# A change to a kernel

A Trainium2 kernel in Tile. Each change is traced through the code before it is run; then its result is given, and at the end why.

## The inputs

From the reference program:

~~~python
D_MODEL = 1024
BATCH = 1
SEQ = 512
DEPTH = 2
N_EVEN = (DEPTH + 1) // 2
N_ODD = DEPTH // 2
GLA_HEADS = 4
GLA_DK = 64
GLA_DV = 128
GLA_GATE_RANK = 16
GLA_GATE_TAU = 16.0
GLA_CHUNK = 64
DSA_HEADS = 4
DSA_HEAD_DIM = 128
IDX_HEADS = 8
IDX_DIM = 64
DSA_TOPK = 256
POOL_WINDOWS = (2, 4, 8, 16)
POOL_GROUPS = 4
POOL_CH = 128
SB_HEADS = 4
SB_HEAD_DIM = 128
BLOCK_Q = 128
ROPE_THETA = 10000.0
NORM_EPS = 1e-6
D_FF = ((8 * D_MODEL + 3 * 256 - 1) // (3 * 256)) * 256
AB_SPLITS = (GLA_HEADS * GLA_DK, GLA_HEADS * GLA_DK, GLA_HEADS * GLA_DV, GLA_GATE_RANK,
             GLA_HEADS * GLA_DV,
             DSA_HEADS * DSA_HEAD_DIM, DSA_HEADS * DSA_HEAD_DIM, DSA_HEADS * DSA_HEAD_DIM,
             IDX_HEADS * IDX_DIM, IDX_DIM, IDX_HEADS)
AB_IN = sum(AB_SPLITS)
D_MIX_AB = GLA_HEADS * GLA_DV + DSA_HEADS * DSA_HEAD_DIM
CD_SPLITS = (POOL_GROUPS * POOL_CH, SB_HEADS * SB_HEAD_DIM, SB_HEADS * SB_HEAD_DIM,
             SB_HEADS * SB_HEAD_DIM)
~~~

The reference program's inputs, by name, type and shape:

~~~text
x: float32 [1, 512, 1024]
c: float32 [1, 1024]
positions: int32 [1, 512]
ada_w: float32 [2, 1024, 6144]
ada_b: float32 [2, 6144]
mix_norm: float32 [2, 1024]
ffn_norm: float32 [2, 1024]
ffn_w1: float32 [2, 1024, 5632]
ffn_w2: float32 [2, 2816, 1024]
ab_w_in: float32 [1, 1024, 3672]
gla_gate_up: float32 [1, 16, 256]
gla_gate_b: float32 [1, 256]
gla_out_norm: float32 [1, 128]
dsa_q_norm: float32 [1, 128]
dsa_k_norm: float32 [1, 128]
ab_w_out: float32 [1, 1024, 1024]
cd_w_in: float32 [1, 1024, 2048]
pool_w: float32 [1, 4, 128, 128]
pool_scale: float32 [1, 512]
sb_q_norm: float32 [1, 128]
sb_k_norm: float32 [1, 128]
cd_w_out: float32 [1, 1024, 1024]
~~~

## The kernel

This version passes the check below. Parts that the changes do not touch are left out, as marked.

~~~python
import math
import numpy as np
import concourse.bass as bass
import concourse.tile as tile
from concourse import mybir
from concourse._compat import with_exitstack
F32 = mybir.dt.float32
F32R = mybir.dt.float32r
BF16 = mybir.dt.bfloat16
I32 = mybir.dt.int32
AF = mybir.ActivationFunctionType
ALU = mybir.AluOpType
PSUM = bass.MemoryType.PSUM
P = 128
T = 512
D = 1024
KD = D // P
NTB = T // P
FF = 2816
NF = FF // P
# ... lines 21 to 28 left out
def _consts():
    parts = []
    def add(name, a):
        a = np.broadcast_to(np.asarray(a, np.float32), (P, np.asarray(a).shape[-1]))
        KC[name] = (sum(q.shape[1] for q in parts), a.shape[1])
        parts.append(a)
# ... lines 35 to 40 left out
    col = q[i % 32] * np.where(i % 64 < 32, -1.0, 1.0)
    add("fcol", col[:, None])
# ... lines 43 to 53 left out
_KC = _consts()
_KA = ("ident", "ones", "addmask", "topmask", "gmask", "strict", "tri")
@with_exitstack
def trunk(ctx, tc, x, c, positions, ada_w, ada_b, ffn_w1, ffn_w2, ab_w_in, gla_gate_up,
          dsa_q_norm, dsa_k_norm, ab_w_out, cd_w_in, pool_w, cd_w_out, prm, w0, kc, out):
    nc = tc.nc
    act = nc.scalar.activation
    V = nc.vector
    G = nc.gpsimd
# ... lines 63 to 69 stand in the diff
    heap = ctx.enter_context(tc.tile_pool(name="heap", bufs=HEAP))
    tiny = ctx.enter_context(tc.tile_pool(name="tiny", bufs=8))
    pp = ctx.enter_context(tc.tile_pool(name="pp", bufs=8, space=PSUM))
    ET = mybir.EngineType
    MANUAL = {ET.PE, ET.Activation, ET.DVE, ET.Pool}
    ctx.enter_context(tc.manual_schedule(engines={ET.PE}))
    uid = [0]
    def nm(s):
        uid[0] += 1
        return f"{s}_{uid[0]}"
    def slot(dt=F32, w=512, name="s"):
        return heap.tile([P, w], dt, tag="s", name=nm(name))
    def bank(name="b"):
# ... lines 83 to 88 stand in the diff
        return (wp.tile([P, w], F32R, tag="whi", name=nm("whi")),
                wp.tile([P, w], F32R, tag="wlo", name=nm("wlo")))
    lo_eng = [nc.vector]
    def split(hi, lo, src):
        act(hi, src, AF.Copy)
        lo_eng[0].tensor_tensor(lo, src, hi, op=ALU.subtract)
    def mm3(ps, ah, al, bh, bl, first, last):
        mm(ps, ah, bh, start=first, stop=False)
        mm(ps, ah, bl, start=False, stop=False)
        mm(ps, al, bh, start=False, stop=last)
    def mm3_late(ps, ops):
        n = len(ops)
        for i, (ah, al, bh, bl, w_is_a) in enumerate(ops):
            mm(ps, ah, bh, start=i == 0, stop=False)
            mm(ps, *((ah, bl) if w_is_a else (al, bh)), start=False, stop=False)
        for i, (ah, al, bh, bl, w_is_a) in enumerate(ops):
            mm(ps, *((al, bh) if w_is_a else (ah, bl)), start=False, stop=i == n - 1)
    cond = const.tile([P, 8], F32, name="cond")
    craw = const.tile([P, 8], F32, name="craw")
    nc.scalar.dma_start(craw, c[0].rearrange("(p j) -> p j", j=8))
    cond2 = const.tile([P, 16], F32, name="cond2")
    kt = const.tile([P, kc.shape[1]], F32, name="kt")
    K0 = 2 * P + 66
    nc.scalar.dma_start(kt[:, 0:K0], kc[:, 0:K0])
# ... lines 113 to 115 left out
    def K(name):
        o, w = KC[name]
        return kt[:, o:o + w]
# ... lines 119 to 121 left out
    G.memset(idle, 0.0)
    nhalf = const.tile([P, 8], F32, name="nhalf")
    G.memset(nhalf, -0.5)
    act(cond, craw, AF.Silu)
    condz = const.tile([P, 8, 32], F32, name="condz")
    G.memset(condz, 0.0)
    V.tensor_copy(condz[:, :, 0:1], cond.unsqueeze(2))
# ... lines 129 to 131 left out
    act(cond2, craw2, AF.Silu)
    xh = [[None, None] for _ in range(NTB)]
    def load_x(eng):
        for tb in range(NTB):
            for n in range(2):
                xh[tb][n] = slot(name="x")
                eng.dma_start(xh[tb][n], x[0, tb * P:(tb + 1) * P, n * 512:(n + 1) * 512])
# ... lines 139 to 149 left out
    def sincos(ang, sin_out, cos_out, shape3=None):
        w = ang.shape[-1]
        k = slot(w=w, name="rk")
        V.tensor_scalar(k, ang, 1.0 / (2 * math.pi), MAGIC, ALU.mult, ALU.add)
        yield
        V.tensor_scalar(k, k, -MAGIC, None, ALU.add)
        yield
        for cc in (C1, C2, C3):
            V.scalar_tensor_tensor(ang, k, -cc, ang, ALU.mult, ALU.add)
            yield
        V.tensor_scalar(ang, ang, LIM, -LIM, ALU.min, ALU.max)
        act(sin_out, ang, AF.Sin)
# ... lines 162 to 184 stand in the diff
            mm(ps[32 * g:32 * g + 32, :], condz[:, j, :], rows[j], start=j < 4, stop=j >= 4)
    def ada_strip(l, s, acc2, lag):
        src = ada_w[l].rearrange("(p j) n -> p j n", j=8)
# ... lines 188 to 200 stand in the diff
        ps = bank("ac")
        for k in range(8):
            mm(ps[:, k:k + 1], acc2[k // 4][:, (k % 4) * P:(k % 4 + 1) * P], ones[:, 0:1],
               start=True, stop=True)
        V.tensor_tensor(adaT[:, l, s * 8:s * 8 + 8], ps[:, 0:8],
                        prmT[:, l * 48 + s * 8:l * 48 + s * 8 + 8], op=ALU.add)
    def ada_amul(l, which):
# ... lines 208 to 254 stand in the diff
            mm(ps[:, 2 * k:2 * k + 2], acc2[k // 4][:, (k % 4) * P:(k % 4 + 1) * P], K("sel"),
               start=True, stop=True)
        at = slice(s0 * 8, s0 * 8 + 16)
        V.tensor_tensor(adaT[:, l, at].rearrange("p (v k) -> p k v", v=2),
                        ps[:, 0:16].rearrange("p (k v) -> p k v", v=2),
# ... lines 260 to 289 stand in the diff
            ps = bank("gb")
            for i in range(2):
                mm(ps, onesr, acc2[n][i], start=i == 0, stop=i == 1)
            act(g[:, n * 512:(n + 1) * 512], ps, AF.Copy)
        return g
    def rstd(dst, src, n, inv):
        G.tensor_scalar(dst, src, inv, EPS, ALU.mult, ALU.add)
        G.tensor_tensor(dst, dst, nhalf[:, 0:n], op=ALU.pow)
    def norm_tb(tb):
        ss = small(2, "ss")
        for n in range(2):
            junk = slot(BF16, name="junk")
            act(junk, xh[tb][n], AF.Square, accum_out=ss[:, n:n + 1])
        r = small(1, "r")
        G.tensor_tensor(r, ss[:, 0:1], ss[:, 1:2], op=ALU.add)
        rstd(r, r, 1, 1.0 / D)
        xn = [slot(name="xn"), slot(name="xn")]
        for n in range(2):
            V.tensor_scalar(xn[n], xh[tb][n], r, None, ALU.mult)
        return xn
    class H:
        pass
    def new_h():
# ... lines 313 to 325 stand in the diff
        lo = h.lo[k // 2][:, k % 2, t0:t0 + w]
        if hi_act:
            act(hi, h32, AF.Copy)
        else:
            V.tensor_copy(hi, h32)
        V.tensor_tensor(lo, h32, hi, op=ALU.subtract)
    def hT(h, k, a, b):
        return h.hi[k // 2][:, k % 2, a:b], h.lo[k // 2][:, k % 2, a:b]
    def load_cols(w, c0, n):
        rt = raw_tile()
        r3 = rt[:, 0:8 * n].rearrange("p (k n) -> p k n", k=8)
        nc.sync.dma_start(r3, w.rearrange("(k p) n -> p k n", p=P)[:, :, c0:c0 + n])
        return r3
    def cols_tile(r3, j):
        hi, lo = whl()
        h3 = hi.rearrange("p (k n) -> p k n", k=8)
        l3 = lo.rearrange("p (k n) -> p k n", k=8)
        split(h3, l3, r3[:, :, j * P:(j + 1) * P])
        return h3, l3
    def load_rows(w, k0, nk, c0, n):
        rt = raw_tile()
        r3 = rt[:, 0:nk * n].rearrange("p (k n) -> p k n", k=nk)
        nc.sync.dma_start(r3, w[k0 * P:(k0 + nk) * P, c0:c0 + n].rearrange("(k p) n -> p k n", p=P))
        return r3
    def f1(ps, w3, h, a, b, M=P, late=False):
        if late:
            mm3_late(ps, [(w3[0][:, k, 0:M], w3[1][:, k, 0:M]) + hT(h, k, a, b) + (True,) for k in range(KD)])
            return
        for k in range(KD):
            hh, hl = hT(h, k, a, b)
            mm3(ps, w3[0][:, k, 0:M], w3[1][:, k, 0:M], hh, hl, k == 0, k == KD - 1)
    def f1_pair(w, c0, h):
        r3 = load_cols(w, c0, 256)
        res = []
        for j in range(2):
            w3 = cols_tile(r3, j)
            ps = bank("f1")
            f1(ps, w3, h, 0, T, late=True)
            res.append(ps)
            yield ps
    def f2_weights(w, c0):
        ws = []
        for q in range(2):
            r3 = load_rows(w, 4 * q, 4, c0, 512)
            for j in range(2):
                hi, lo = whl()
                split(hi.rearrange("p (k n) -> p k n", k=2), lo.rearrange("p (k n) -> p k n", k=2),
                      r3[:, 2 * j:2 * j + 2, :])
                ws.append((hi, lo))
        return ws
    def f2_mm(ps, ws, h, tb, k0, k1):
        for k in range(k0, k1):
            hh, hl = hT(h, k, tb * P, (tb + 1) * P)
            hi, lo = ws[k // 2]
            s = slice((k % 2) * 512, (k % 2 + 1) * 512)
            mm3(ps, hh, hl, hi[:, s], lo[:, s], k == 0, k == KD - 1)
    def f2(w, c0, h, done):
        ws = f2_weights(w, c0)
        for half in range(2):
            tbs = (2 * half, 2 * half + 1)
            pss = [bank("f2") for _ in tbs]
# ... lines 387 to 406 left out
    def residual(tb, n, ps, g):
        tmp = slot(name="res")
        V.tensor_tensor(tmp, ps, g[:, n * 512:(n + 1) * 512], op=ALU.mult)
        V.tensor_tensor(xh[tb][n], xh[tb][n], tmp, op=ALU.add)
    def out_weights(w, half):
        ws = []
        for q in range(2):
            r3 = load_rows(w, 4 * half + 2 * q, 2, 0, D)
            for j in range(2):
                hi, lo = whl()
                split(hi, lo, r3[:, j, :])
                ws.append((hi, lo))
        return ws
    def out_mm(ws, mix, tb, n):
        ps = bank("op")
        for k in range(4):
            s = slice(n * 512, (n + 1) * 512)
            mh, ml = mix.at(k, tb)
            mm3(ps, mh, ml, ws[k][0][:, s], ws[k][1][:, s], k == 0, k == 3)
        return ps
    class Mix:
# ... lines 428 to 430 left out
        def put(self, i):
            if self.t[i] is None:
                self.t[i] = (slot(F32R, name="mixhi"), slot(F32R, name="mixlo"))
            return self.t[i]
        def at(self, k, tb):
            i, j = (tb, k) if self.by_tb else (k, tb)
            return tuple(q[:, j * P:(j + 1) * P] for q in self.t[i])
    def run(main, *sides, keep=()):
        live = [iter(g) for g in sides]
        for _ in main:
            live = [g for g in live if next(g, "end") != "end"]
            for g in keep:
                next(g, None)
        while live:
            live = [g for g in live if next(g, "end") != "end"]
    def delay(g, n):
        for _ in range(n):
            yield
        yield from g
    def times(g, n):
        g = iter(g)
        while True:
            for _ in range(n):
                if next(g, "end") == "end":
                    return
            yield
    def chain(*gens):
        for g in gens:
            yield from g
# ... lines 460 to 463 left out
    rows = {}
    ws0 = [None] * KD
    def st_ada(s_, n):
        src = ada_w[0].rearrange("(p j) n -> p j n", j=8)
        c0 = s_ * D + n * 512
        rows[s_, n] = []
        for q in range(2):
            if n == 0 or (s_, q) == (0, 1):
                for j in range(4 * q, 4 * q + 4):
                    r_ = slot(name="ar")
# ... lines 474 to 483 stand in the diff
        nc.sync.dma_start(wt[1], w0[k * P:(k + 1) * P, 512:624])
        ws0[k] = wt
    load_x(nc.sync)
    st_ada(1, 0)
    st_ada(0, 0)
    for k in range(4):
        st_w(k)
    st_ada(1, 1)
# ... lines 492 to 494 left out
    nc.sync.dma_start(kt[:, K0:], kc[:, K0:])
    wbank = bank("wm")
    def warm(n):
        for _ in range(n):
            mm(wbank, idle[:, 0:P], idle, start=True, stop=True)
    def st_row(s_, n):
        ps = bank("ad")
        ada_mm(ps, rows[s_, n], 0, 8)
        acc = slot(name="acc")
        act(acc, ps, AF.Copy)
        return acc
    def st_cols(n, accs):
        ps = bank("adac")
        for k in range(4):
            for s_ in range(2):
                mm(ps[:, s_ * 4 + k:s_ * 4 + k + 1], accs[s_][:, k * P:(k + 1) * P], ones[:, 0:1],
                   start=True, stop=True)
        ks = slice(4 * n, 4 * n + 4)
# ... lines 513 to 519 left out
    def st_tp(k):
        tp = bank("tp")
        for tb in range(NTB):
            st_tp1(tp, k, tb)
        return tp
    def st_h(k, tp):
        h32 = slot(name="h32")
        act(h32, tp, AF.Identity, scale=amul[:, 0, 0, k:k + 1], bias=adaT[:, 0, k:k + 1])
        hh, hl = hT(h0, k, 0, T)
        V.tensor_copy(hh, h32)
        V.tensor_tensor(hl, h32, hh, op=ALU.subtract)
    def st_w_split(k):
        wa, wb = ws0[k]
        whi, wlo = whl()
        act(whi[:, 0:512], wa, AF.Copy)
        act(whi[:, 512:624], wb, AF.Copy)
        V.tensor_tensor(wlo[:, 0:512], wa, whi[:, 0:512], op=ALU.subtract)
        V.tensor_tensor(wlo[:, 512:624], wb, whi[:, 512:624], op=ALU.subtract)
        return whi, wlo
    acc_ps = []
    def st_mm(k, w):
        whi, wlo = w
        if not acc_ps:
            acc_ps.extend(bank("ko") for _ in range(5))
        hh, hl = hT(h0, k, 0, T)
        tiles = [(acc_ps[i][0:112 if i == 4 else P], slice(i * P, 624 if i == 4 else (i + 1) * P))
                 for i in (4, 0, 1, 2, 3)]
        for ps, c in tiles:
            mm(ps, whi[:, c], hh, start=k == 0, stop=False)
            mm(ps, wlo[:, c], hh, start=False, stop=False)
        for ps, c in tiles:
# ... lines 551 to 572 left out
    for tb in range(NTB):
        for k in range(4):
            st_tp1(tps[k], k, tb)
    for _ in rot_gen():
# ... lines 577 to 623 left out
        V.tensor_tensor(t, acc_ps[i], cosT, op=ALU.mult)
        V.tensor_tensor(t, t, sq, op=ALU.add)
        iqr.append(t)
    iqs = []
    def iq_split(i):
        t = iqr[i]
        for e in range(2):
            a, b = slice(64 * e, 64 * e + 64), slice(64 - 64 * e, 128 - 64 * e)
            s2 = slot(F32R, name="iqs")
# ... lines 633 to 647 left out
        for tb in range(NTB):
# ... lines 649 to 704 left out
    def topk():
        for tb in (1, 2, 3):
            n = P * (tb + 1)
            acc = slot(w=n, name="isc")
# ... lines 709 to 723 left out
    def select():
        rounds = [(tb, r) for r in range(16) for tb in (3, 2, 1)]
        for i, (tb, r) in enumerate(rounds):
            acc = iscore[tb - 1]
# ... lines 728 to 738 left out
        for ps in f1_pair(w_ab, 256, h0):
# ... lines 740 to 745 left out
        for p, ps in enumerate(kps):
# ... lines 747 to 751 left out
        for p, ps in enumerate(f1_pair(w_ab, 0, h0)):
# ... lines 753 to 778 left out
    def head_rstd(raw, dst):
        ss = small(4, "hss")
# ... lines 781 to 834 left out
    def gla_state():
# ... lines 836 to 850 left out
        gst.append(slot(name="gst").rearrange("p (c q n) -> p c q n", c=2, q=2))
        for tb in range(NTB):
# ... lines 853 to 866 left out
            for cch in range(2):
# ... lines 868 to 870 left out
                for p in range(2):
                    dst = gst[n // 2][:, n % 2, p, :]
# ... lines 873 to 878 left out
    def gla_out():
# ... lines 880 to 889 left out
        def sB(tb):
            y = slot(name="gy")
            ss = small(4, "gss")
# ... lines 893 to 921 left out
        def sC(tb):
# ... lines 923 to 926 left out
            hi, lo = mixA.put(tb)
# ... lines 928 to 939 left out
    def dsa():
        units = [(tb, hh) for tb in range(NTB) for hh in range(4)]
        stt = {}
        def s1(u):
# ... lines 944 to 960 left out
        def s2(u):
# ... lines 962 to 970 left out
        def s3(u):
# ... lines 972 to 977 left out
            hi, lo = (q[:, hh * P:(hh + 1) * P] for q in mixB.put(tb))
# ... lines 979 to 991 left out
    ada0 = {}
    sst = small_stuff()
    for s_ in (2, 3, 4):
        ada0[s_] = []
    ad = delay(chain(*(ada_strip(0, s_, ada0[s_], 1) for s_ in (2, 3, 4))), 2)
# ... lines 997 to 1006 left out
        delay(gla_state(), 7), delay(gla_out(), 8), keep=(ad,))
    lo_eng[0] = nc.vector
    g = gatep.tile([P, D], F32, tag="g", name=nm("gate"))
    for n in range(2):
        ps = bank("gb")
        mm(ps, ones, ada0[2][n], start=True, stop=True)
        V.tensor_tensor(g[:, n * 512:(n + 1) * 512], ps, gb0[n], op=ALU.add)
    def outproj_first(w, half, mix, g):
        ws = out_weights(w, half)
        for tb in range(NTB):
            for n in range(2):
                ps = out_mm(ws, mix, tb, n)
                residual(tb, n, ps, g)
# ... lines 1020 to 1022 left out
    for i, _ in enumerate(ds_):
        next(ad, None)
        if i % 2 == 1:
            next(op, None)
        if i in (8, 18):
            ada_fin(0, 3 + i // 18, ada0[3 + i // 18])
    for _ in ad:
        pass
    for _ in op:
        pass
    def boundary(ws, mix, g, l, which, nxt):
        h = new_h()
        xa = []
        for tb in range(3):
            for n in range(2):
                residual(tb, n, out_mm(ws, mix, tb, n), g)
            if tb < 2:
                xa.append(norm_tb(tb))
        for n in range(2):
            for k in range(4 * n, 4 * n + 4):
                h_k(h, l, which, xa, k, 0, False)
            residual(3, n, out_mm(ws, mix, 3, n), g)
        return tail(h, l, which, nxt)
    def tail(h, l, which, nxt):
        xb = [norm_tb(2), norm_tb(3)]
        it = nxt(h)
        next(it)
        next(it)
        next(it)
        for k in range(8):
            h_k(h, l, which, xb, k, 256, False)
        for _ in it:
            pass
        return h
    def ffn_first(l):
        w1 = ffn_w1[l]
        def nxt(h):
            rg = load_cols(w1, 0, 256)
            ru = load_cols(w1, FF, 256)
            pss = []
            for i in range(2):
                for r3 in (rg, ru):
                    w3 = cols_tile(r3, i)
                    ps = bank("f1")
                    f1(ps[:, 0:256], w3, h, 0, 256, late=True)
                    pss.append((ps, w3))
                    yield
            for ps, w3 in pss:
                f1(ps[:, 256:512], w3, h, 256, 512)
# ... lines 1072 to 1136 stand in the diff
                pass
        for i in range(NF - NT_ + 2, NF):
            kts.append(kt(i))
        last4 = [(i, kts[i]) for i in range(NF - NT_, NF)]
        hn = None if last else new_h()
        xa = []
        for tb in range(NTB):
            for n in range(2):
                if tb == 3 and not last:
                    for k in range(4 * n, 4 * n + 4):
# ... lines 1147 to 1166 stand in the diff
        ops = [[hT(h, k, tb * P, (tb + 1) * P)
                + tuple(q[:, (k % 2) * 512:(k % 2 + 1) * 512] for q in ws[k // 2]) + (False,)
                for k in range(KD)] for tb in range(2)]
        for kk in range(4):
            for tb in range(2):
                for k in (2 * kk, 2 * kk + 1):
                    hh, hl, whi, wlo, _ = ops[tb][k]
                    mm(pss[tb], hh, whi, start=k == 0, stop=False)
                    mm(pss[tb], hl, whi, start=False, stop=False)
            if kk % 2:
                yield
        for kk in range(4):
            for tb in range(2):
                for k in (2 * kk, 2 * kk + 1):
                    hh, hl, whi, wlo, _ = ops[tb][k]
                    mm(pss[tb], hh, wlo, start=False, stop=k == KD - 1)
            if kk % 2:
                yield
        for tb in range(2, 4):
# ... lines 1186 to 1192 stand in the diff
        tp = bank("tp")
        for hh in range(4):
            nc.tensor.transpose(tp[:, hh * P:(hh + 1) * P], a[:, hh * P:(hh + 1) * P], ident)
        if outs[0] == "tb":
            dst = [(outs[1][tb][0], outs[1][tb][1], tp)]
        else:
            dst = [tuple(t[:, tb * P:(tb + 1) * P] for t in outs[1][hh]) + (tp[:, hh * P:(hh + 1) * P],)
                   for hh in range(4)]
        for hi, lo, src in dst:
            act(hi, src, AF.Copy, scale=sc)
        for hi, lo, src in dst:
            V.scalar_tensor_tensor(lo, src, sc, hi, ALU.mult, ALU.subtract)
    def sb_norm(outs, scale_col, extra, pend):
        sc = const.tile([P, 1], F32, name=nm("sbsc"))
        V.tensor_scalar(sc, prm2T[:, scale_col:scale_col + 1], extra, None, ALU.mult)
        def done(tb, ps):
            rw = slot(name="sraw")
            act(rw, ps, AF.Copy)
# ... lines 1211 to 1213 left out
            V.tensor_tensor(rw3, rw3, r.unsqueeze(2).to_broadcast([P, 4, P]), op=ALU.mult)
            pend.add(lambda: transpose_split(rw, outs, tb, sc))
        return done
    def in_cd():
        sb["q"] = [(slot(F32R, name="sqhi"), slot(F32R, name="sqlo")) for _ in range(4)]
        sb["k"] = [(slot(F32R, name="skhi"), slot(F32R, name="sklo")) for _ in range(4)]
        pend = Pend(3)
        qd = sb_norm(("head", sb["q"]), 7, 1.0, pend)
        for tb in range(NTB):
            qd(tb, h2.first[tb])
        yield from pend.over(f2(w_cd, 1024, h2, sb_norm(("tb", sb["k"]), 8, P ** -0.5, pend)))
        yield from pend.over(pool_mix(pend))
        sb["v"] = [slot(name="sv") for _ in range(NTB)]
        yield from pend.over(f2(w_cd, 1536, h2, lambda tb, ps: act(sb["v"][tb], ps, AF.Copy)))
# ... lines 1228 to 1230 left out
    tc.keep_in_program_order(V.tensor_copy(tri, K("tri")))
    UN = (((0, 0),), ((1, 0), (3, 384)), ((2, 0),))
    UW = (512, 512, 256)
    where = {0: (0, 0), 1: (1, 0), 3: (1, 384), 2: (2, 0)}
    def diag(ap, u):
        if u == 1:
            return ap.rearrange("p (a b) -> p a b", b=P)[:, 0::3, :]
        return ap[:, 0:P].unsqueeze(1)
# ... lines 1239 to 1241 left out
    def sbatt():
        zz = {}
        def stA(hh):
# ... lines 1245 to 1247 left out
            for u, js in enumerate(UN):
                z = bank("z")
                for j, o in js:
# ... lines 1251 to 1253 left out
                    mm3(z[:, o:o + n], kh, kl, qh, ql, True, True)
                zb.append(z)
# ... lines 1256 to 1270 left out
            lo = [slot(F32R, w=w, name="splo") for w in UW]
# ... lines 1272 to 1276 left out
        def stB(hh):
            zs, hi, lo = zz[hh]
            pss = []
            for u, js in enumerate(UN):
                ps = bank("sn")
                for j, o in js[::-1]:
                    n = T - P * j
                    ops = []
                    for j2 in range(j, 4):
                        u2, o2 = where[j2]
                        d = (j2 - j) * P
                        for t in (hi, lo):
                            ops.append((tri if j2 == j else onesr, t[u2][:, o2:o2 + T - P * j2], o + d))
                    for i, (lt, r, c0) in enumerate(ops):
                        mm(ps[:, c0:o + n], lt, r, start=i == 0, stop=i == len(ops) - 1)
                pss.append(ps)
            for u, w in enumerate(UW):
                V.tensor_tensor(zs[u], zs[u], pss[u][:, 0:w], op=ALU.subtract)
            for u in range(3):
                d = diag(zs[u], u)
                G.affine_select(d, d, [[0, 2 if u == 1 else 1], [1, P]], ALU.is_gt, NEG, base=0,
# ... lines 1298 to 1300 left out
        def stC(hh):
            zs, _, _ = zz.pop(hh)
            o = bank("so")
            for j in range(4):
                u, c0 = where[j]
                mm(o[:, j * P:T], sb["v"][j][:, hh * P:(hh + 1) * P], zs[u][:, c0:c0 + T - j * P],
                   start=j == 0, stop=j == 3)
            hi, lo = mixD.put(hh)
            act(hi, o, AF.Copy)
            V.tensor_tensor(lo, o, hi, op=ALU.subtract)
# ... lines 1311 to 1314 left out
    def pool_mix(pend):
# ... lines 1316 to 1318 left out
        for c0 in (0, 256):
            for ps in f1_pair(w_cd, c0, h2):
                u = slot(name="pu")
                act(u, ps, AF.Copy)
                s = u
                sft = 1
                for _ in range(gi + 1):
                    s2 = slot(name="ps")
                    V.tensor_tensor(s2[:, sft:T], s[:, sft:T], s[:, 0:T - sft], op=ALU.add)
                    V.tensor_copy(s2[:, 0:sft], s[:, 0:sft])
                    s = s2
# ... lines 1330 to 1332 left out
                V.scalar_tensor_tensor(po, s, 1.0 / w, u, ALU.mult, ALU.subtract)
                t16 = small(16, "t16")
                V.tensor_tensor(t16, s[:, 0:16], K("icnt")[:, gi * 16:gi * 16 + 16], op=ALU.mult)
                V.tensor_tensor(po[:, 0:16], t16, u[:, 0:16], op=ALU.subtract)
                pend.add(lambda gi=gi, po=po: pool_out(gi, po, pw))
                gi += 1
                yield
    def pool_out(gi, po, pw):
        ps = bank("py")
        mm(ps, pw[:, gi * P:(gi + 1) * P], po, start=True, stop=True)
        sc = prm2T[:, 3 + gi:4 + gi]
        hi, lo = mixC.put(gi)
        act(hi, ps, AF.Copy, scale=sc)
        V.scalar_tensor_tensor(lo, ps, sc, hi, ALU.mult, ALU.subtract)
# ... lines 1347 to 1364 stand in the diff
def _arrays(inputs):
    a = {n: np.ascontiguousarray(inputs[n]) for n in _INS}
    a["prm"] = np.ascontiguousarray(np.concatenate([inputs[n].reshape(-1, P) for n in _PRM]).T)
    w = inputs["ab_w_in"][0]
    a["w0"] = np.ascontiguousarray(np.concatenate([w[:, 3088:3672], w[:, 1000:1040]], axis=1))
    a["kc"] = _KC
    return a
def kernel(**inputs):
    import concourse.bacc as _bacc
# ... lines 1374 to 1376 left out
    for name, a in _arrays(inputs).items():
        arrays[f"in_{name}_dram"] = a
        aps.append(nc.dram_tensor(f"in_{name}_dram", a.shape, mybir.dt.from_np(a.dtype),
                                  kind="ExternalInput").ap())
    out = nc.dram_tensor("out_0_dram", (1, T, D), F32, kind="ExternalOutput").ap()
# ... lines 1382 to 1385 left out
~~~

## The check

Each version is built for the chip and then run in the instruction-level simulator with its race detector on. The run must end, and the outputs must be finite and agree with the reference within bounds. A version can fail by a data race, a semaphore race, a deadlock, NaN or inf, wrong values, a read of memory that it has not written, or a refusal by the build. The simulator fills memory that was never written with NaN and refuses most reads of bytes that still belong to an earlier tile. Tile gives a tile its slot at its first write; tiles of one tag take their slots in the order in which the code first writes them, while other ready work may be reordered; a deadlock over slots is found when the kernel is built.

## Change 1, to the kernel above

~~~diff
--- before.py
+++ after.py
@@ -63,7 +63,7 @@
     mm = nc.tensor.matmul
     const = ctx.enter_context(tc.tile_pool(name="const", bufs=1))
     rawp = ctx.enter_context(tc.tile_pool(name="rawp", bufs=2))
-    adap = ctx.enter_context(tc.tile_pool(name="adap", bufs=1))
+    adap = ctx.enter_context(tc.tile_pool(name="adap", bufs=2))
     wp = ctx.enter_context(tc.tile_pool(name="wp", bufs=4))
     hp = ctx.enter_context(tc.tile_pool(name="hp", bufs=4))
     gatep = ctx.enter_context(tc.tile_pool(name="gatep", bufs=1))
@@ -83,6 +83,8 @@
         return pp.tile([P, 512], F32, tag="b", name=nm(name))
     def small(w=1, name="t"):
         return tiny.tile([P, w], F32, tag=f"t{w}", name=nm(name))
+    def ada_tile():
+        return adap.tile([P, 1024], F32, tag="ada", name=nm("ada"))
     def raw_tile():
         return rawp.tile([P, 2048], F32, tag="raw", name=nm("raw"))
     def whl(w=1024):
@@ -162,23 +164,6 @@
         act(k, ang, AF.Abs)
         act(cos_out, k, AF.Sin, bias=K("halfpi"), scale=-1.0)
         yield
-    def ada_acc(dst, rt, q, E):
-        if E is G:
-            r3 = rt.rearrange("p (j n) -> p j n", j=4)
-            E.tensor_tensor(r3, r3, cond[:, 4 * q:4 * q + 4].unsqueeze(2).to_broadcast([P, 4, 512]), op=ALU.mult)
-            E.tensor_tensor(rt[:, 0:1024], rt[:, 0:1024], rt[:, 1024:2048], op=ALU.add)
-            if q:
-                E.tensor_tensor(dst, dst, rt[:, 0:512], op=ALU.add)
-                E.tensor_tensor(dst, dst, rt[:, 512:1024], op=ALU.add)
-            else:
-                E.tensor_tensor(dst, rt[:, 0:512], rt[:, 512:1024], op=ALU.add)
-            return
-        for j in range(4):
-            r, c_ = rt[:, j * 512:(j + 1) * 512], cond[:, 4 * q + j:4 * q + j + 1]
-            if q + j == 0:
-                E.tensor_scalar(dst, r, c_, None, ALU.mult)
-            else:
-                E.scalar_tensor_tensor(dst, r, c_, dst, ALU.mult, ALU.add)
     def ada_mm(ps, rows, j0, j1):
         for j in range(j0, j1):
             g = j % 4
@@ -188,13 +173,16 @@
         for n in range(2):
             acc = slot(name="acc")
             for q in range(2):
-                rt = adap.tile([P, 2048], F32, tag="ada", name=nm("ada")).rearrange("p (j n) -> p j n", j=8)
                 c0 = s * D + n * 512 + q * 256
-                tc.keep_in_program_order(nc.sync.dma_start(rt, src[:, :, c0:c0 + 256]))
+                rows = []
+                for h in range(2):
+                    rt = ada_tile().rearrange("p (j n) -> p j n", j=4)
+                    tc.keep_in_program_order(nc.sync.dma_start(rt, src[:, 4 * h:4 * h + 4, c0:c0 + 256]))
+                    rows += [rt[:, j] for j in range(4)]
                 for _ in range(lag):
                     yield
                 ps = bank("ad")
-                ada_mm(ps[:, 0:256], [rt[:, j] for j in range(8)], 0, 8)
+                ada_mm(ps[:, 0:256], rows, 0, 8)
                 act(acc[:, q * 256:(q + 1) * 256], ps[:, 0:256], AF.Copy)
             acc2.append(acc)
     def ada_cols(l, s, acc2):
@@ -208,47 +196,45 @@
         V.scalar_tensor_tensor(amul[:, l, which, :], adaT[:, l, 8 + 24 * which:16 + 24 * which], 1.0,
                                prmT[:, 96 + 16 * which + l * 8:104 + 16 * which + l * 8],
                                ALU.add, ALU.mult)
-    def ada_vec(l, s, acc2, E, lag):
+    def ada_acc(dst, rt, col, first):
+        r3 = rt.rearrange("p (j n) -> p j n", j=2)
+        for j in range(2):
+            if first and j == 0:
+                V.tensor_scalar(dst, r3[:, j], col(j), None, ALU.mult)
+            else:
+                V.scalar_tensor_tensor(dst, r3[:, j], col(j), dst, ALU.mult, ALU.add)
+    def ada_vec(l, s, acc2):
+        src = ada_w[l].rearrange("(p j) n -> p j n", j=8)
         for n in range(2):
-            acc2.append(slot(name="acc"))
-            if s in (2, 5):
-                b = slot(w=512, name="abrow")
-                nc.scalar.dma_start(b[0:1], ada_b[l:l + 1, s * D + n * 512:s * D + (n + 1) * 512])
-            for q in range(2):
-                c0 = s * D + n * 512
-                rt = adap.tile([P, 2048], F32, tag="ada", name=nm("ada"))
-                ld = nc.sync.dma_start(
-                    rt.rearrange("p (j n) -> p j n", j=4),
-                    ada_w[l].rearrange("(p j) n -> p j n", j=8)[:, 4 * q:4 * q + 4, c0:c0 + 512])
-                tc.keep_in_program_order(ld)
-                for _ in range(lag):
-                    yield
-                ada_acc(acc2[n], rt, q, E)
-            if s in (2, 5):
-                E.tensor_tensor(acc2[n][0:1], acc2[n][0:1], b[0:1], op=ALU.add)
-                hi, lo = slot(F32R, name="acchi"), slot(F32R, name="acclo")
-                E.tensor_copy(hi, acc2[n])
-                E.tensor_tensor(lo, acc2[n], hi, op=ALU.subtract)
-                acc2[n] = hi, lo
+            c0 = s * D + n * 512
+            acc = slot(name="acc")
+            b = slot(w=512, name="abrow")
+            nc.scalar.dma_start(b[0:1], ada_b[l:l + 1, c0:c0 + 512])
+            for q in range(4):
+                rt = ada_tile()
+                tc.keep_in_program_order(nc.sync.dma_start(
+                    rt.rearrange("p (j n) -> p j n", j=2), src[:, 2 * q:2 * q + 2, c0:c0 + 512]))
+                yield
+                ada_acc(acc, rt, lambda j: cond[:, 2 * q + j:2 * q + j + 1], q == 0)
+            V.tensor_tensor(acc[0:1], acc[0:1], b[0:1], op=ALU.add)
+            hi, lo = slot(F32R, name="acchi"), slot(F32R, name="acclo")
+            V.tensor_copy(hi, acc)
+            V.tensor_tensor(lo, acc, hi, op=ALU.subtract)
+            acc2.append((hi, lo))
     def ada_pair(l, s0, acc2):
         src = ada_w[l].rearrange("(p j) n -> p j n", j=16)
         for n in range(2):
             dst = slot(name="acc")
             acc2.append(dst)
-            for q in range(4):
-                rt = adap.tile([P, 2048], F32, tag="ada", name=nm("ada"))
-                r3 = rt.rearrange("p (j n) -> p j n", j=4)
+            for q in range(8):
+                rt = ada_tile()
+                r3 = rt.rearrange("p (j n) -> p j n", j=2)
                 for v in range(2):
                     c0 = (s0 + v) * D + n * 512
-                    ld = nc.sync.dma_start(r3[64 * v:64 * v + 64], src[:, 4 * q:4 * q + 4, c0:c0 + 512])
-                    tc.keep_in_program_order(ld)
+                    tc.keep_in_program_order(nc.sync.dma_start(
+                        r3[64 * v:64 * v + 64], src[:, 2 * q:2 * q + 2, c0:c0 + 512]))
                 yield
-                for j in range(4):
-                    c_ = cond2[:, 4 * q + j:4 * q + j + 1]
-                    if q + j == 0:
-                        V.tensor_scalar(dst, r3[:, j], c_, None, ALU.mult)
-                    else:
-                        V.scalar_tensor_tensor(dst, r3[:, j], c_, dst, ALU.mult, ALU.add)
+                ada_acc(dst, rt, lambda j: cond2[:, 2 * q + j:2 * q + j + 1], q == 0)
     def pair_fin(l, s0, acc2):
         ps = bank("ac")
         for k in range(8):
@@ -260,30 +246,10 @@
                         prmT[:, l * 48 + s0 * 8:l * 48 + s0 * 8 + 16].rearrange("p (v k) -> p k v", v=2),
                         op=ALU.add)
         ada_amul(l, s0 // 3)
-    def after(g, n, fn):
-        for i, _ in enumerate(g):
-            if i == n:
-                fn()
-            yield
     def ada_fin(l, s, acc2):
         ada_cols(l, s, acc2)
         if s in (1, 4):
             ada_amul(l, s // 3)
-    def ada_seq(l, ss, store, fin, E=None, lag=1):
-        prev = []
-        for s in ss:
-            store[s] = []
-            for i, _ in enumerate(ada_vec(l, s, store[s], E or V, lag)):
-                if i == 2:
-                    for q in prev:
-                        ada_fin(l, q, store[q])
-                    prev = []
-                yield
-            if fin and s not in (2, 5):
-                prev = [s]
-        if prev:
-            yield
-            ada_fin(l, prev[0], store[prev[0]])
     def gate_bcast(acc2):
         g = gatep.tile([P, D], F32, tag="g", name=nm("gate"))
         for n in range(2):
@@ -313,13 +279,19 @@
         h = H()
         h.hi = [hp.tile([P, 2, T], F32R, tag="hhi", name=nm("hhi")) for _ in range(4)]
         h.lo = [hp.tile([P, 2, T], F32R, tag="hlo", name=nm("hlo")) for _ in range(4)]
+        h.f = {}
         return h
     def h_k(h, l, which, xns, k, t0, hi_act):
         w = P * len(xns)
         tp = bank("tp")
         for i, xn in enumerate(xns):
             nc.tensor.transpose(tp[:, i * P:(i + 1) * P], xn[k // 4][:, (k % 4) * P:(k % 4 + 1) * P], ident)
-        h32 = slot(w=w, name="h32")
+        if which:
+            if k % 2 == 0:
+                h.f[k // 2, t0 // 256] = slot(name="hf").rearrange("p (k t) -> p k t", k=2)
+            h32 = h.f[k // 2, t0 // 256][:, k % 2]
+        else:
+            h32 = slot(w=w, name="h32")
         act(h32, tp[:, 0:w], AF.Identity, scale=amul[:, l, which, k:k + 1],
             bias=adaT[:, l, which * 24 + k:which * 24 + k + 1])
         hi = h.hi[k // 2][:, k % 2, t0:t0 + w]
@@ -474,10 +446,11 @@
                     nc.sync.dma_start(r_, src[:, j, c0:c0 + 512])
                     rows[s_, n].append(r_)
             else:
-                t = raw_tile() if s_ else adap.tile([P, 2048], F32, tag="ada", name=nm("ada"))
-                t = t.rearrange("p (j n) -> p j n", j=4)
-                nc.sync.dma_start(t, src[:, 4 * q:4 * q + 4, c0:c0 + 512])
-                rows[s_, n] += [t[:, j] for j in range(4)]
+                w = 4 if s_ else 2
+                for j in range(4 * q, 4 * q + 4, w):
+                    t = (raw_tile() if s_ else ada_tile()).rearrange("p (j n) -> p j n", j=w)
+                    nc.sync.dma_start(t, src[:, j:j + w, c0:c0 + 512])
+                    rows[s_, n] += [t[:, i] for i in range(w)]
     def st_w(k):
         wt = slot(name="w0a"), slot(w=112, name="w0b")
         nc.sync.dma_start(wt[0], w0[k * P:(k + 1) * P, 0:512])
@@ -1072,65 +1045,217 @@
             h.first = [p_ for p_, _ in pss]
             yield
         return nxt
-    def ffn(l, h, g, side=(), side2=(), last=False, nxt=None):
+    NP = 4
+    NQ = (NF - NP) // 2
+    def ffn(l, h, g, side2=(), last=False, nxt=None):
         w1, w2 = ffn_w1[l], ffn_w2[l]
-        side = iter(side)
-        gt = []
-        for i in range(NF):
-            gt.append(slot(name="g"))
+        gt = {}
         def glu(i, pg, pu):
             s = slot(name="silu")
             act(s, pg, AF.Silu)
+            gt[i] = slot(name="g")
             V.tensor_tensor(gt[i], s, pu, op=ALU.mult)
         for i in range(2):
             glu(i, h.first[2 * i], h.first[2 * i + 1])
         acc = [[None, None] for _ in range(NTB)]
+        gs = [None] * NF
+        def gsplit(src):
+            ghi, glo = slot(F32R, name="ghi"), slot(F32R, name="glo")
+            split(ghi, glo, src)
+            return ghi, glo
+        def kt_load(i):
+            kt.r3 = load_rows(w2, i, 2, 0, D)
         def kt(i):
-            if i % 2 == 0:
-                kt.r3 = load_rows(w2, i, 2, 0, D)
+            if i % 2 == 0 and i:
+                kt_load(i)
             hi, lo = whl()
             split(hi, lo, kt.r3[:, i % 2, :])
-            ghi, glo = slot(F32R, name="ghi"), slot(F32R, name="glo")
-            split(ghi, glo, gt[i])
-            return ghi, glo, hi, lo
+            if i < NP:
+                t = gsplit(gt[i])
+                gs[i] = [t + (0,), t + (256,)]
+            elif i % 2 == 0:
+                t = [gsplit(gt[i, n]) for n in range(2)]
+                for p in range(2):
+                    gs[i + p] = [t[n] + (256 * p,) for n in range(2)]
+            return hi, lo
         def mmk(i, q, tb, n):
             if acc[tb][n] is None:
                 acc[tb][n] = bank("w2")
-            ghi, glo, hi, lo = q
+            ghi, glo, o = gs[i][tb // 2]
+            hi, lo = q
+            t = slice(o + (tb % 2) * P, o + (tb % 2 + 1) * P)
             s = slice(n * 512, (n + 1) * 512)
-            mm3(acc[tb][n], ghi[:, tb * P:(tb + 1) * P], glo[:, tb * P:(tb + 1) * P], hi[:, s], lo[:, s],
-                i == 0, i == NF - 1)
+            mm3(acc[tb][n], ghi[:, t], glo[:, t], hi[:, s], lo[:, s], i == 0, i == NF - 1)
         def w1_tile(i):
             if i % 2 == 0:
                 w1_tile.r = [load_cols(w1, i * P, 256), load_cols(w1, FF + i * P, 256)]
             return [cols_tile(r3, i % 2) for r3 in w1_tile.r]
+        ht = {}
+        f = h.f
+        def t_split(name, src, j, dst=None):
+            hi, lo = dst or (slot(F32R, name="thi"), slot(F32R, name="tlo"))
+            h3, l3 = (q if dst else q.rearrange("p (k t) -> p k t", k=2) for q in (hi, lo))
+            split(h3, l3, src)
+            ht[name, j] = h3, l3
+        def t_sums():
+            for j in range(2):
+                V.tensor_tensor(f[j, 0], f[j, 1], f[j, 0], op=ALU.subtract)
+                V.tensor_tensor(f[j, 1], f[j + 2, 1], f[j, 1], op=ALU.subtract)
+                V.tensor_tensor(f[j + 2, 1], f[j + 2, 1], f[j, 0], op=ALU.subtract)
+                V.tensor_tensor(f[j + 2, 0], f[j + 2, 0], f[j + 2, 1], op=ALU.subtract)
+                t_split("T2", f[j + 2, 1], j)
+                yield
+            for name, (r, c_) in (("T3", (0, 1)), ("T1", (0, 0))):
+                for j in range(2):
+                    t_split(name, f[j + r, c_], j)
+                yield
+        def t4_split():
+            for j in range(2):
+                t_split("T4", f[j + 2, 0], j, (h.hi[j][:, :, 256:512], h.lo[j][:, :, 256:512]))
+        def moving(name, k):
+            if name == "B11":
+                return hT(h, k, 0, 256)
+            if name == "B21":
+                return hT(h, k + 4, 0, 256)
+            if name == "B22":
+                return hT(h, k + 4, 256, 512)
+            return tuple(q[:, k % 2] for q in ht[name, k // 2])
+        raw = {}
+        def q_load(n):
+            c0 = (FF if n % 2 else 0) + (NP + n // 2 * 2) * P
+            if n % 3 == 2:
+                ts = [ada_tile().rearrange("p (k n) -> p k n", k=4) for _ in range(2)]
+                for r, t in enumerate(ts):
+                    nc.sync.dma_start(t, w1[512 * r:512 * r + 512, c0:c0 + 256].rearrange("(k p) n -> p k n", p=P))
+            else:
+                r3 = load_cols(w1, c0, 256)
+                ts = [r3[:, 0:4], r3[:, 4:8]]
+            raw[n] = ts
+        wq = {}
+        NS = 7 * NQ
+        def prep(s):
+            if s == NS:
+                kts.append(kt(0))
+            if s == NS + 1:
+                kts.append(kt(1))
+            if s >= NS:
+                return
+            q, st = divmod(s, 7)
+            (a11, a12), (a21, a22) = raw[2 * q], raw[2 * q + 1]
+            if st == 0:
+                prep.x = gatep.tile([P, D], F32, tag="g", name=nm("s1")).rearrange("p (k n) -> p k n", k=4)
+                V.tensor_tensor(prep.x, a21, a22, op=ALU.add)
+            if st == 1:
+                prep.y = [slot(name="s2").rearrange("p (k n) -> p k n", k=4) for _ in range(2)]
+                for p in range(2):
+                    c_ = slice(p * P, (p + 1) * P)
+                    V.tensor_tensor(prep.y[p], prep.x[:, :, c_], a11[:, :, c_], op=ALU.subtract)
+            if st == 2:
+                V.tensor_tensor(a21, a11, a21, op=ALU.subtract)
+            if st == 3:
+                for p in range(2):
+                    V.tensor_tensor(prep.y[p], a12[:, :, p * P:(p + 1) * P], prep.y[p], op=ALU.subtract)
+            hi, lo = (t.rearrange("p (k n) -> p k n", k=4) for t in whl())
+            if st in (2, 6):
+                for p in range(2):
+                    c_ = slice(p * P, (p + 1) * P)
+                    split(hi[:, :, c_], lo[:, :, c_], prep.y[p])
+            else:
+                split(hi, lo, {0: a11, 1: a12, 3: a21, 4: prep.x, 5: a22}[st])
+            wq[s] = hi, lo
+            if st == 3 and 2 * q + 3 < 2 * NQ:
+                q_load(2 * q + 3)
+            if st == 5 and 2 * q + 4 < 2 * NQ:
+                q_load(2 * q + 4)
+            if s == NS - 7:
+                kt_load(0)
+        STEPS = (("a", True, "B11"), ("b", True, "B21"), ("a", False, "T2"), ("c", True, "T3"),
+                 ("a", False, "T1"), ("c", False, "T4"), ("a", False, "B22"))
+        cur = {}
+        ends = {}
+        def step_mm(s):
+            bk, start, mv = STEPS[s % 7]
+            if start:
+                cur[bk] = bank("f1")
+            hi, lo = wq.pop(s)
+            for p in range(2):
+                ps = cur[bk][:, p * 256:(p + 1) * 256]
+                c_ = slice(p * P, (p + 1) * P)
+                for k in range(4):
+                    bh, bl = moving(mv, k)
+                    mm(ps, hi[:, k, c_], bh, start=start and k == 0 and p == 0, stop=False,
+                       skip_group_check=not start or p == 1)
+                    mm(ps, hi[:, k, c_], bl, start=False, stop=False, skip_group_check=not start or p == 1)
+                    mm(ps, lo[:, k, c_], bh, start=False, stop=k == 3, skip_group_check=not start or p == 1)
+        def keep(name, src, fn=AF.Copy):
+            ends[name] = slot(name="e")
+            act(ends[name], src, fn)
+        def fin_t2(i):
+            V.tensor_tensor(ends["s"], ends["s"], ends["f"], op=ALU.mult)
+            gt[i, 1] = ends["s"]
+        def post(s):
+            q, st = divmod(s, 7)
+            i = NP + 2 * q
+            a, b, c_ = cur["a"], cur.get("b"), cur.get("c")
+            if st == 0:
+                keep("p1", a)
+                if q:
+                    fin_t2(i - 2)
+            elif st == 1:
+                V.tensor_tensor(ends["p1"], b, ends["p1"], op=ALU.add)
+            elif st == 2:
+                keep("u2", a)
+                act(ends["p1"], ends["p1"], AF.Silu)
+            elif st == 3:
+                keep("p7", c_)
+            elif st == 4:
+                keep("u4", a)
+            elif st == 5:
+                V.tensor_tensor(ends["u2"], c_, ends["u2"], op=ALU.add)
+                V.tensor_tensor(ends["p7"], ends["u4"], ends["p7"], op=ALU.add)
+                ends["f"] = ends["p7"]
+            else:
+                V.tensor_tensor(ends["p1"], ends["p1"], ends["u2"], op=ALU.mult)
+                gt[i, 0] = ends["p1"]
+                keep("s", a, AF.Silu)
+                if s == NS - 1:
+                    fin_t2(i)
+        kts = []
         with tc.manual_schedule(engines=MANUAL):
             nxt_t = w1_tile(2)
-            kts = []
-            for i in range(2, NF):
-                cur = nxt_t
-                if i + 1 < NF:
+            sums = t_sums()
+            for i in range(2, NP):
+                cur_t = nxt_t
+                if i + 1 < NP:
                     nxt_t = w1_tile(i + 1)
+                    for n in range(3):
+                        q_load(n)
                 else:
-                    kts += [kt(0), kt(1)]
+                    prep(0)
+                    prep(1)
                 pss = []
-                for w3 in cur:
+                for n, w3 in enumerate(cur_t):
                     ps = bank("f1")
                     f1(ps, w3, h, 0, T)
                     pss.append(ps)
+                    if i == NP - 1 and n == 0:
+                        prep(2)
+                    next(sums, None)
                 glu(i, *pss)
-                next(side, None)
-            for _ in side:
-                pass
-            g = g() if callable(g) else g
+            for s in range(NS):
+                prep(s + 3)
+                step_mm(s)
+                post(s)
+                if s == 1:
+                    t4_split()
             NT_ = 4
             side2 = iter(side2)
             for i in range(NF - NT_):
-                if i % 2 == 0:
-                    next(side2, None)
                 if i + 2 < NF:
                     kts.append(kt(i + 2))
                 for tb in range(NTB):
+                    if tb % 2 == 0:
+                        next(side2, None)
                     for n in range(2):
                         mmk(i, kts[i], tb, n)
             for _ in side2:
@@ -1147,20 +1272,26 @@
                         h_k(hn, l + 1, 0, xa, k, 0, False)
                 for i, q in last4:
                     mmk(i, q, tb, n)
-                residual(tb, n, acc[tb][n], g)
-                if last:
-                    nc.sync.dma_start(out[0, tb * P:(tb + 1) * P, n * 512:(n + 1) * 512], xh[tb][n])
+                if tb == 0:
+                    y = slot(name="y")
+                    act(y, acc[tb][n], AF.Copy)
+                    acc[tb][n] = y
+                    if n == 0:
+                        continue
+                    g = g()
+                for m in range(2) if tb == 0 else (n,):
+                    residual(tb, m, acc[tb][m], g)
+                    if last:
+                        nc.sync.dma_start(out[0, tb * P:(tb + 1) * P, m * 512:(m + 1) * 512], xh[tb][m])
             if tb < 2 and not last:
                 xa.append(norm_tb(tb))
         if last:
             return None
         return tail(hn, l + 1, 0, nxt)
     h1 = boundary(out_weights(ab_w_out[0], 1), mixB, g, 0, 1, ffn_first(0))
-    ada1 = {}
-    adap0, adap1 = [], []
-    side0 = chain(ada_seq(0, (5,), ada0, True), ada_pair(1, 0, adap0),
-                  after(ada_seq(1, (2,), ada1, False), 2, lambda: pair_fin(1, 0, adap0)))
-    side0b = ada_pair(1, 3, adap1)
+    ada1 = {s_: [] for s_ in range(2, 6)}
+    ada0[5], adap0 = [], []
+    side0 = chain(ada_vec(0, 5, ada0[5]), ada_pair(1, 0, adap0), ada_vec(1, 2, ada1[2]))
     def cd_first(h):
         ws = f2_weights(cd_w_in[0], 512)
         pss = [bank("f2") for _ in range(NTB)]
@@ -1186,7 +1317,11 @@
             f2_mm(pss[tb], ws, h, tb, 0, 8)
         h.first = pss
         yield
-    h2 = ffn(0, h1, lambda: gate_bcast(ada0[5]), side0, side0b, nxt=cd_first)
+    def mid0():
+        gate = gate_bcast(ada0[5])
+        pair_fin(1, 0, adap0)
+        return gate
+    h2 = ffn(0, h1, mid0, side0, nxt=cd_first)
     w_cd = cd_w_in[0]
     sb = {}
     def transpose_split(a, outs, tb, sc):
@@ -1347,18 +1482,21 @@
     tc.keep_in_program_order(nc.scalar.preload_act_table_set(EXPLN))
     gl = {}
     def fin1():
-        pair_fin(1, 3, adap1)
-        yield
         gl["g1"] = gate_bcast(ada1[2])
         yield
     def l1_main():
         yield from in_cd()
         yield from outproj_first(cd_w_out[0], 0, mixC, gl["g1"])
     lo_eng[0] = nc.gpsimd
-    run(l1_main(), fin1(), delay(sbatt(), 6))
+    ad = chain(*(ada_strip(1, s_, ada1[s_], 1) for s_ in (3, 4)))
+    run(l1_main(), fin1(), delay(sbatt(), 6), keep=(ad,))
+    for _ in ad:
+        pass
+    for s_ in (3, 4):
+        ada_fin(1, s_, ada1[s_])
     lo_eng[0] = nc.vector
     h3 = boundary(out_weights(cd_w_out[0], 1), mixD, gl["g1"], 1, 1, ffn_first(1))
-    ffn(1, h3, lambda: gate_bcast(ada1[5]), ada_seq(1, (5,), ada1, False), last=True)
+    ffn(1, h3, lambda: gate_bcast(ada1[5]), ada_vec(1, 5, ada1[5]), last=True)
 _INS = ["x", "c", "positions", "ada_w", "ada_b", "ffn_w1", "ffn_w2", "ab_w_in", "gla_gate_up",
         "dsa_q_norm", "dsa_k_norm", "ab_w_out", "cd_w_in", "pool_w", "cd_w_out"]
 _PRM = ["ada_b", "mix_norm", "ffn_norm", "gla_gate_b", "gla_out_norm", "pool_scale", "sb_q_norm", "sb_k_norm"]
~~~

### Trace

1. Hunks in order.
   - `adap` goes from one 8 KiB slot to two 4 KiB slots per partition, through `ada_tile`; the byte total is unchanged.
   - The old `ada_acc` goes. `ada_strip` takes two half tiles.
   - `ada_vec` and `ada_pair` use quarter-size loads on DVE. `after` and `ada_seq` are removed.
   - `h_k` with `which=1` keeps h in fp32 in `h.f`, 8 heap slots.
   - `st_ada` uses `ada_tile`.
   - `ffn` computes hidden blocks 4 to 21 by a seven-product 2×2 scheme, with `prep.x` in tag "g", and delays the gate to `mid0`.
   - Layer 1 shifts and scales (3, 4) become strips inside `run`.

2. Are the seven products the right algebra? A11, A12 are the gate columns for K halves 0 and 1; A21, A22 the up columns. B is h by K half and token half. `t_sums` for j=0: `f[0,0]`=B12−B11=T1, `f[0,1]`=B22−B12=T3, `f[2,1]`=B22−T1=T2, `f[2,0]`=B21−T2=−T4. In `prep`, x=A21+A22=S1, y=S1−A11=S2, a21 becomes A11−A21=S3, and y later becomes A12−S2=S4. Weights by step are A11, A12, S2, S3, S1, A22, S4.

3. Bank a holds P1, then P1+P6, then +P5, then +P3 = C12. Bank b holds P2. Bank c holds P7, then P7−P4. `post`: p1+b=C11; c+u2=U2+P7−P4=C21; u4+p7=C22. The products are silu(C11)·C21 and silu(C12)·C22, stored in `gt[i,0]` and `gt[i,1]`. These match gate and up for both token halves.

4. Operand overwrites. Is y overwritten with S4 before S2 is split? The st=2 split precedes the st=3 subtract, and Tile orders the write after those reads. S1 reads a21 at st=0, before st=2 replaces it. T4 goes into `h.hi[j][:, :, 256:512]`, j=0,1, which is B12. `moving` reads only B11, B21 and B22 from h, and the full-width `f1` calls ended at i=3. T4 is written after s=1 and read at s=5.

5. Is everything in `t_sums` emitted? It has four yields: j=0, j=1, T3, T1. `next(sums, None)` runs 2×2=4 times, so T1 is split before s=0. `h.f` is filled for t0=0 in `boundary` and t0=256 in `tail`, each 256 wide.

6. PSUM bits. `start` is set only at k=0, p=0 of a starting step. The Trainium skill's PSUM page says `first_mm` clears the whole bank over the written quadrants and that a later matmul overwrites where the bit is clear. Columns 256–511 (p=1) are therefore overwritten first and then accumulated. Steps 2, 4 and 6 continue on bank a after ACT has read it; the same page says the hardware allows a synchronised read mid-group, here each step also ends both halves with `stop=k == 3` before the read, and Tile supplies the semaphore.

7. Raw loads. n=0, 1 take raw slots and n=2 both ada slots. `q_load(3)` at q=0 st=3 follows the last read of a12 of n=0; `q_load(4)` at st=5 follows a22 of n=1. At q=1 st=3, n=5 takes the ada tiles of n=2, whose last read was just emitted. NQ=9, last n=17. `kt_load(0)` at s=56 takes the raw slot of n=15, freed at q=7 st=5; n=16 holds the other until q=8 st=3, before `kt(2)`.

8. Weight slots (4 pairs). At i=3 there are two w1 pairs plus prep 0 and 1; prep 2 follows the first `f1`. At step s, `prep(s+3)` brings s..s+3, four. At s=60 the pairs are 60, 61, 62 and kt 0; at s=61 they are 61, 62, kt 0, kt 1. At s=62 `prep(65)` returns. No cycle.

9. Tag "g" with one slot: the attention gate's last residual is in `boundary`, before `prep(0)`. `prep(7)` is emitted at s=4, after S1's split in `prep(4)`. `gate_bcast` comes after all of them.

10. Banks in the down projection: `acc` takes all 8, and `side0` uses no bank. `g()` is called after both tb=0 banks are copied to y, so two are free: gb, gb, then ac reusing an evacuated one. `mid0` sets `amul[:, 1, 0]` before `h_k(hn, …)` at tb=3.

11. Index checks. `gs[i][tb // 2]` gives offset 0 or 256 for i<4 and `256 * p` for pairs; q=8 gives i=20, 21. `fin_t2(i - 2)` at the next st=0 reads the old "s" and "f" before they are replaced. `fin_t2(20)` closes the loop, before `kt(20)`.

12. `ada_vec`: four tiles of two rows cover j=0..7. `ada_pair`: eight tiles cover 16. The lambdas over q are called at once. `st_ada(0, 1)` takes exactly two ada tiles, w=2. An `ada_strip` trip fills both ada slots and multiplies before the next fill.

13. Heap. Near s=61 at most about 8 x, 18 pair halves or plain g, 4 split, 12 T, 4 ends: about 47. `HEAP` is in the omitted lines. In layer 1 the four strip accumulators live to the end of `run`, beside q, k, v and the mixes; the total cannot be formed. The extra "ad" bank there is written and copied within one trip. `ada_fin(1, 3)` and `(1, 4)` precede `boundary`.

14. Weighing. No fault shows on the printed lines. The riskiest access is the second half of each product bank, written without `start`; the `p == 0` start just before it closes that. The residual doubt is heap or bank space in layer 1, which would be a deadlock at build. The forecast is a pass.

Verdict before the run: it passes the check (chance of passing: 75 in 100).

### Result

The version passed the check. It also gave the right result on a Trainium2 chip.

## Why change 1 passed

A near version deadlocked:

~~~text
DeadlockException: Deadlock detected!
Tile ac_1279_6517 (needed by I-6518, InstMatmult from kernel.py::244) is waiting for a slot of tag 'b' of pool 'pp' (bufs=8); all of that tag's slots are held by w2_1184_5972, w2_1185_5976, w2_1186_5980, w2_1187_5984, w2_1189_5992, w2_1190_5996, w2_1191_6000, w2_1192_6004.
Tile whi_1288_6583 (needed by I-6585, InstActivation from kernel.py::95) is waiting for a slot of tag 'whi' of pool 'wp' (bufs=4); all of that tag's slots are held by whi_1260_6405, whi_1268_6451, whi_1273_6491, whi_1283_6545.
[cut]
~~~

From that version to this one (the hunks that bear on the fault; one other is left out):

~~~diff
--- before.py
+++ after.py
@@ -222,7 +222,6 @@
             V.tensor_tensor(lo, acc, hi, op=ALU.subtract)
             acc2.append((hi, lo))
-    def ada_pair(l, s0):
+    def ada_pair(l, s0, acc2):
         src = ada_w[l].rearrange("(p j) n -> p j n", j=16)
-        acc2 = []
         for n in range(2):
             dst = slot(name="acc")
@@ -237,6 +236,4 @@
                 yield
                 ada_acc(dst, rt, lambda j: cond2[:, 2 * q + j:2 * q + j + 1], q == 0)
-        yield
-        pair_fin(l, s0, acc2)
     def pair_fin(l, s0, acc2):
         ps = bank("ac")
@@ -1263,5 +1261,4 @@
             for _ in side2:
                 pass
-        g = g()
         for i in range(NF - NT_ + 2, NF):
             kts.append(kt(i))
@@ -1276,7 +1273,15 @@
                 for i, q in last4:
                     mmk(i, q, tb, n)
-                residual(tb, n, acc[tb][n], g)
-                if last:
-                    nc.sync.dma_start(out[0, tb * P:(tb + 1) * P, n * 512:(n + 1) * 512], xh[tb][n])
+                if tb == 0:
+                    y = slot(name="y")
+                    act(y, acc[tb][n], AF.Copy)
+                    acc[tb][n] = y
+                    if n == 0:
+                        continue
+                    g = g()
+                for m in range(2) if tb == 0 else (n,):
+                    residual(tb, m, acc[tb][m], g)
+                    if last:
+                        nc.sync.dma_start(out[0, tb * P:(tb + 1) * P, m * 512:(m + 1) * 512], xh[tb][m])
             if tb < 2 and not last:
                 xa.append(norm_tb(tb))
@@ -1286,6 +1291,6 @@
     h1 = boundary(out_weights(ab_w_out[0], 1), mixB, g, 0, 1, ffn_first(0))
     ada1 = {s_: [] for s_ in range(2, 6)}
-    ada0[5] = []
-    side0 = chain(ada_vec(0, 5, ada0[5]), ada_pair(1, 0), ada_vec(1, 2, ada1[2]))
+    ada0[5], adap0 = [], []
+    side0 = chain(ada_vec(0, 5, ada0[5]), ada_pair(1, 0, adap0), ada_vec(1, 2, ada1[2]))
     def cd_first(h):
         ws = f2_weights(cd_w_in[0], 512)
@@ -1313,5 +1318,9 @@
         h.first = pss
         yield
-    h2 = ffn(0, h1, lambda: gate_bcast(ada0[5]), side0, nxt=cd_first)
+    def mid0():
+        gate = gate_bcast(ada0[5])
+        pair_fin(1, 0, adap0)
+        return gate
+    h2 = ffn(0, h1, mid0, side0, nxt=cd_first)
     w_cd = cd_w_in[0]
     sb = {}
~~~

The easiest place to break is PSUM bank supply in the down projection. `mmk` opens all eight `w2` accumulators at i=0 and none closes before `last4`, so anything taking a bank in between waits on banks whose closing matmuls come later in PE's fixed program order.

The near version did this: `ada_pair` ended with `pair_fin`, advanced by `next(side2, None)` inside the i loop. The message shows it: an `ac` tile needed by an `InstMatmult` waits for tag 'b', whose eight slots are all `w2` tiles. The `whi` wait is likely downstream, since later weight splits queue behind the stuck matmuls.

Here `ada_pair` touches no PSUM. `mid0` runs only after both tb=0 accumulators are copied out by `act(y, acc[tb][n], AF.Copy)`, which frees two banks. `gate_bcast` takes two, and `ac` reuses one evacuated by its ACT copy. The tb=0 residuals then read `y` in SBUF.

The near version's `g = g()` before `last4` would likely have met the same eight held banks through `gb`; that alone was not run. The rule comes from the code (`bufs=8`, manual PE order) and the message.

The trace in hindsight. The forecast was right. Step 10 decided it: `acc` takes all eight banks, the side work uses none, and `g()` follows both tb=0 copies. Step 14 ranked the half-bank writes as riskiest instead, while the near run shows bank supply broke first. Two figures are off. Step 13 says "about 47", but its listed parts (8, 18, 4, 12, 4) sum to 46. Step 1 calls the loads of `ada_vec` and `ada_pair` quarter-size, but they are half the earlier ones: an `ada_tile` there holds two rows of 512 where the old tile held four. The recounts of steps 5, 7, 8, 9, 11 and 12 hold. Step 13 rested on the omitted `HEAP` and left layer 1 open; the pass settles that slots and banks suffice there.

To carry over. When side work or a gate is moved into a loop whose open accumulators hold every PSUM slot, and PE's program order is fixed by `manual_schedule`, list each `bank()` call reachable before the first accumulator's last read, and require that it come before the accumulators open or after a copy or other last read that frees a bank.
